# A change to a kernel

A Trainium2 kernel in raw Bass. Each change is traced through the code before it is run; then its result is given, and at the end why.

## The inputs

From the reference program:

~~~python
D_MODEL = 1024
BATCH = 1
SEQ = 256
DEPTH = 2
CHUNK = 64
Q_BLOCK = 128
EPS = 1e-6
A_HEADS = 4
A_QK_DIM = 32
A_V_DIM = 64
B_HEADS = 6
B_DIM = 64
CONV_WIDTH = 4
C_HEADS = 6
C_Q_LORA = 192
C_KV_LORA = 128
C_NOPE = 64
C_ROPE = 32
C_V_DIM = 64
ROPE_THETA = 10000.0
D_MIX = A_HEADS * A_V_DIM + B_HEADS * B_DIM + C_HEADS * C_V_DIM
IN_SIZES = (A_HEADS * A_QK_DIM, A_HEADS * A_QK_DIM, A_HEADS * A_QK_DIM, A_HEADS * A_QK_DIM, A_HEADS * A_V_DIM,
            B_HEADS * B_DIM, B_HEADS * B_DIM, B_HEADS * B_DIM, B_HEADS * B_DIM, B_HEADS, B_HEADS,
            C_Q_LORA, C_KV_LORA, C_ROPE)
IN_WIDTH = sum(IN_SIZES)
D_FF = 3584
N_EXPERTS = 8
TOP_K = 2
EXPERT_BLOCK = 256
kernel_name = "hybrid_hymba_diff_mlstm_mla_moe_block"
~~~

The reference program's inputs, by name, type and shape:

~~~text
x: float32 [1, 256, 1024]
c: float32 [1, 1024]
positions: int32 [1, 256]
w_ada: float32 [2, 2, 1024, 3072]
b_ada: float32 [2, 2, 3072]
g_norm: float32 [2, 4, 1024]
w_in: float32 [2, 1024, 2668]
w_out: float32 [2, 1024, 1024]
lam_q1: float32 [2, 32]
lam_k1: float32 [2, 32]
lam_q2: float32 [2, 32]
lam_k2: float32 [2, 32]
g_diff: float32 [2, 64]
w_conv: float32 [2, 4, 768]
b_conv: float32 [2, 768]
b_igate: float32 [2, 6]
b_fgate: float32 [2, 6]
g_mlstm: float32 [2, 384]
g_q_lat: float32 [2, 192]
g_kv_lat: float32 [2, 128]
w_uq: float32 [2, 192, 576]
w_ukv: float32 [2, 128, 768]
w_gate_d: float32 [1, 1024, 3584]
w_up_d: float32 [1, 1024, 3584]
w_down_d: float32 [1, 3584, 1024]
w_router: float32 [1, 1024, 8]
b_router: float32 [1, 8]
w_gate_e: float32 [1, 8, 1024, 3584]
w_up_e: float32 [1, 8, 1024, 3584]
w_down_e: float32 [1, 8, 3584, 1024]
~~~

## The kernel

This version passes the check below. Parts that the changes do not touch are left out, as marked.

~~~python
from contextlib import ExitStack
import numpy as np
import concourse.bass as bass
from concourse import mybir
F32 = mybir.dt.float32
F32R = mybir.dt.float32r
I32 = mybir.dt.int32
U32 = mybir.dt.uint32
ALU = mybir.AluOpType
ACT = mybir.ActivationFunctionType
AX = mybir.AxisListType
P = 128
T, D, L = 256, 1024, 2
TB = T // P
KD = D // P
CHUNK, EPS = 64, 1e-6
AH, AQ, AV = 4, 32, 64
BH, BD, CW = 6, 64, 4
CH, CQL, CKV, CN, CR, CV = 6, 192, 128, 64, 32, 64
FF, NE = 3584, 8
# ... lines 21 to 27 left out
SLOTS, SW = 7, 256
FT = FF // P
STAGES = FT // 2
EARLY = SLOTS - D // SW
USES = 3 * STAGES
# ... lines 33 to 35 left out
HI = 3
WIDE = 192
SLOTS_E = 2 * SLOTS
C_ID, C_TRI, C_CAUS, C_MU, C_MK, C_IOTA, C_ROT, C_FREQ, C_SEL, C_END = 0, 128, 256, 384, 512, 640, 1152, 1184, 1185, 1193
PAIRS = 2 * T
# ... lines 41 to 62 left out
def weight_uses():
# ... lines 64 to 79 left out
    for s in range(STAGES):
# ... lines 81 to 83 left out
        uses.append(("down", 0, s))
# ... lines 85 to 88 left out
def expert_uses():
    uses = []
    for s in range(STAGES):
        uses += [("gu", s, 0), ("gu", s, 1)]
        if s:
            uses.append(("down", s - 1))
    return uses + [("down", STAGES - 1)]
def pack_weights(inputs):
# ... lines 97 to 101 left out
    for kind, a, b in weight_uses():
# ... lines 103 to 108 left out
        elif kind == "down":
# ... lines 110 to 113 left out
def pack_experts(inputs):
    uses = expert_uses()
    out = np.empty((NE, len(uses), P, KD * SW), np.float32)
    tall = {k: inputs[f"w_{k}_e"][0].reshape(NE, KD, P, STAGES, SW) for k in ("gate", "up")}
    flat = inputs["w_down_e"][0].reshape(NE, STAGES, 2, P, D)
    for i, (kind, s, *half) in enumerate(uses):
        if kind == "down":
            out[:, i].reshape(NE, P, 2, D)[...] = flat[:, s].transpose(0, 2, 1, 3)
        else:
            for g, name in enumerate(("gate", "up")):
                k = slice(half[0] * KD // 2, (half[0] + 1) * KD // 2)
# ... lines 125 to 183 left out
def build(nc, ap, out, ypairs):
# ... lines 185 to 188 left out
    expert_at = {u: i for i, u in enumerate(expert_list)}
    assert len(expert_list) == USES and USES % SLOTS_E == 0
# ... lines 191 to 196 left out
    with ExitStack() as ctx:
        def sb(name, shape, dt=F32):
            return ctx.enter_context(nc.sbuf_tensor(name, shape, dt))
        def ps(name, shape):
            return ctx.enter_context(nc.psum_tensor(name, shape, F32))
        def sem(name):
            return ctx.enter_context(nc.semaphore(name))
# ... lines 204 to 211 left out
        with nc.sbuf_tensor("ring_parts", [P, SLOTS, KD * SW], F32R) as ring_parts:
# ... lines 213 to 216 left out
        with nc.sbuf_tensor("scr_parts", [P, KD * T], F32R) as scr_parts:
            pass
        scr = sb("scr", [P, KD, T])
        with nc.sbuf_tensor("h_parts", [P, 2, KD, T], F32R) as h_parts:
            pass
        tok = sb("tok", [P, TB, D])
        mixT = sb("mixT", [P, KD, T])
        con = sb("con", [P, C_END])
# ... lines 225 to 238 stand in the diff
        lam_in = sb("lam_in", [AQ, 4, L])
        lam_pr = sb("lam_pr", [AQ, 2, L])
        lam_e = sb("lam_e", [P, 2, L])
        lam_v = sb("lam_v", [P, L, 2])
# ... lines 243 to 263 left out
        with nc.sbuf_tensor("parts", [P, ARENA], F32R) as parts:
# ... lines 265 to 319 left out
        h_hi, h_lo = h_parts[:, 0, :, :], h_parts[:, 1, :, :]
# ... lines 321 to 324 left out
        sel = cut_parts("ffn", TB, PAIRS)
        cut("ffn", KD * SW - TB * PAIRS)
        w_hi_e = [scr_parts[:, :], parts[:, 0:KD * SW], cut_parts("ffn", KD * SW)]
        assert len(w_hi_e) == HI
        x_hi, x_lo = ([h_parts[:, i, :, j * P:(j + 1) * P] for j in range(TB)] for i in range(2))
# ... lines 330 to 334 left out
        xs = cut("ffn", KD * PAIRS + PAIRS)
# ... lines 336 to 345 left out
        zero8 = cut("route", NE)
        slot = cut("route", 2 * TB)
        msq = cut("route", TB)
        rstd = cut("route", TB)
# ... lines 350 to 356 stand in the diff
        y2 = tok
        ring_at = top["ffn"]
        ring_e = [ring[:, (n_before + i) % SLOTS, :, :] for i in range(SLOTS)] + [cut("ffn", KD, SW) for _ in range(SLOTS_E - SLOTS)]
        w_lo_e = [ring_parts[:, (n_before + i) % SLOTS, :] for i in range(SLOTS)]
        w_lo_e += [parts[:, ring_at + i * KD * SW:ring_at + (i + 1) * KD * SW] for i in range(SLOTS_E - SLOTS)]
# ... lines 362 to 366 left out
        iota = con[:, C_IOTA:C_IOTA + PAIRS]
# ... lines 368 to 382 left out
        params = [(prow[a:b, i, :], src) for i, rows_ in enumerate((rows1, rows2)) for a, b, src in rows_]
# ... lines 384 to 398 left out
        landed_e = [sem(f"landed_e{i}") for i in range(SLOTS_E)]
# ... lines 400 to 444 left out
        gu_full = sem("gu_full")
        silu_done = sem("silu_done")
        act_ready = sem("act_ready")
# ... lines 448 to 452 left out
        hlo_ready = sem("hlo_ready")
        table_ready = sem("table_ready")
        sel_ready = sem("sel_ready")
        xg_full = sem("xg_full")
# ... lines 457 to 462 stand in the diff
        end_full = sem("end_full")
        y1_scaled = sem("y1_scaled")
        y_summed = sem("y_summed")
        ysq_ready = sem("ysq_ready")
        msq_ready = sem("msq_ready")
        end_rstd = sem("end_rstd")
        conv_hi = sem("conv_hi")
        conv_lo = sem("conv_lo")
        x_split = sem("x_split")
        hi_used = sem("hi_used")
# ... lines 473 to 481 left out
        KINDS = ("gate", "up", "down")
        def dense_use(kind, s):
            return 3 * s + KINDS.index(kind)
        def split_free(d):
            s, kind = divmod(d - SPLITS, 3)
            return (down_done if kind == 2 else gu_full), 2 * s + 2
        def split_after(t):
            s = t // 2 + 1
            if s == STAGES:
                return []
            return [dense_use("down", s)] if t % 2 else [dense_use("gate", s), dense_use("up", s)]
# ... lines 493 to 496 left out
        def experts(eng, name, emit, first_variant=128):
# ... lines 498 to 504 left out
            with nc.body(label("next"), valid_engines=own):
                eng.reg_add(turn, turn, 1)
                eng.br_lt(turn, NE, on_true=label("pick"), on_false=label("done"))
# ... lines 508 to 524 left out
            nc.switch_bb(label("done"))
        def blocks(n):
            return [(j, min(P, n - j * P)) for j in range((n + P - 1) // P)]
        def gate_up_of(m, u):
            w = SW if m > 32 else P
            if m == P:
                return PG[:, u % 2, 0:w], PG[:, u % 2, w:2 * w], slice(0, P), w
            return PG[0:P // 2, u % 2, 0:w], PG[P // 2:P, u % 2, 0:w], slice(P // 2, P), w
# ... lines 533 to 537 left out
        def units(n):
            bl = blocks(n)
            return [(s * len(bl) + j, s, j, m) for s in range(STAGES) for j, m in bl]
# ... lines 541 to 546 left out
        def at_unit(e, n, u):
            return e * FT + (FT + (u + 1) * (2 // len(blocks(n))))
        def at_own(e, n, u):
            return e * FT + (u + 1) * (2 // len(blocks(n)))
        def turns(n):
            bl = [(j, m) for j, m in blocks(n)]
            return [(i, j, m) for i, (j, m) in enumerate(sorted(bl, key=lambda x: x[1]))]
# ... lines 554 to 563 left out
        def _(sp):
# ... lines 565 to 573 left out
            for u, (kind, a, b) in enumerate(uses):
                if u >= SLOTS:
                    sp.wait_ge(*last_reader(*uses[u - SLOTS]))
# ... lines 577 to 582 left out
                src = ap["weights"][0:1, at:at + P * n].rearrange("o (p c) -> p (o c)", p=P)
                if n < KD * SW:
                    src = src.rearrange("p (k c) -> p k c", k=KD)
                at += P * n
                sp.dma_start(slot, src).then_inc(landed[slot_of[u]], 16)
            def expert_use(i, e):
                slot = ring_e[i % SLOTS_E].rearrange("p k c -> p (k c)")
                src = ap["experts"][bass.ds(e * (USES * P) + i * P, P), :]
                sp.dma_start(slot, src).then_inc(landed_e[i % SLOTS_E], 16)
            def last_use(i, e):
                kind, s = expert_list[(i - SLOTS_E) % USES][0:2]
                return down_done if kind == "down" else gu_full, e * FT + ((FT if i >= SLOTS_E else 0) + 2 * s + 2)
            for i in range(EARLY):
                sp.wait_ge(*last_reader(*uses[n_before - SLOTS + i]))
                expert_use(i, 0)
            sp.wait_ge(y_full, 3)
            with sp.Fori(0, NE - 1) as e:
                for i in range(EARLY, USES):
                    sp.wait_ge(*last_use(i, e))
                    expert_use(i, e)
                for i in range(EARLY):
                    sp.wait_ge(*last_use(i, e + 1))
                    expert_use(i, e + 1)
# ... lines 606 to 611 stand in the diff
            sp.wait_ge(out_done, 16 * TB)
        @block.tensor
        def _(pe):
            mm = nc.tensor.matmul
# ... lines 616 to 633 left out
            def stats(kind, n, q):
# ... lines 635 to 645 left out
                for b in range(TB):
                    last = mm(bank[:, b:b + 1], s4[:, b * P:(b + 1) * P], ones[:, 0:1], start=True, stop=True)
# ... lines 648 to 651 left out
                for b in range(TB):
                    last = mm(bank[:, b * P:(b + 1) * P], ones[:, :], diag[:, b, :], start=True, stop=True)
# ... lines 654 to 679 left out
            def split_product(out_, w, x, c, first, last):
                c = slice(c, c + P)
# ... lines 682 to 696 left out
            def down_tile(t):
                d = dense_use("down", t // 2)
                pe.wait_ge(split_lo, d + 1)
                for k in range(KD):
                    last = split_product(Yk[:, k, :], d % SPLITS, (act_hi[:, t % 2, :], act_lo[:, t % 2, :]),
                                         t % 2 * D + k * P, t == 0 and k % 2 == 0, t == FT - 1)
                return last
            def mixer(l):
# ... lines 705 to 726 left out
                def a_unit(h, b):
# ... lines 728 to 730 left out
                    r = slice(AQ * h, AQ * (h + 1))
# ... lines 732 to 838 left out
                for i in range(4):
                    bank = take_sc((("rot", i), l))
                    src = qall[CN:CN + CR, 2 * i:2 * i + 2, :].rearrange("p h t -> p (h t)") if i < 3 else zT[CN:CN + CR, :]
                    n = 2 * T if i < 3 else T
                    mm(bank[CN:CN + CR, 0:n], rot, src, start=True, stop=True).then_inc(sc_full, 1)
# ... lines 844 to 888 left out
                for h in range(BH):
# ... lines 890 to 897 left out
                    r = slice(BD * (h % 2), BD * (h % 2) + BD)
# ... lines 899 to 944 left out
                for c in range(D // SW):
                    s = slot("out", c)
                    for j in range(2):
                        for k in range(KD):
                            last = mm(Yk[:, 2 * c + j, :], ring[:, s, k, j * P:(j + 1) * P], mixT[:, k, :],
# ... lines 950 to 974 left out
            for t in range(FT + 1):
                if t < FT:
                    if t >= 2:
                        pe.wait_ge(act_ready, t - 1)
                    gu_tile(t).then_inc(gu_full, 1)
                if t == 3:
                    ada_columns(ADA_DENSE)
                if t >= 1:
                    pe.wait_ge(act_ready, t)
# ... lines 984 to 1005 left out
            for b in range(TB):
                last = mm(bank[:, b * NE:(b + 1) * NE], s4[:, b * P:(b + 1) * P], strip_sum, start=True, stop=True)
# ... lines 1008 to 1020 left out
            for k in range(KD):
                f = slice(k * P, (k + 1) * P)
# ... lines 1023 to 1028 left out
            pe.sem_inc(ye_ready, 2)
            def landed_unit(e, *unit):
                i = expert_at[unit]
                pe.wait_ge(landed_e[i % SLOTS_E], e * (16 * USES // SLOTS_E) + 16 * (i // SLOTS_E + 1))
                return ring_e[i % SLOTS_E].rearrange("p k c -> p (k c)")
            def turn(e, n, u, m):
                pe.wait_ge(act_ready, at_unit(e, n, u))
                if u >= 2:
                    pe.wait_ge(at_ready, at_own(e, n, u - 2))
                r, width = gate_up_of(m, u)[2:]
                for f in range(width // P):
                    last = mm(tr[u % 2][:, f * P:(f + 1) * P], actK[r, u % 2, f * P:(f + 1) * P], ident[r, :],
                              start=True, stop=True)
                last.then_inc(tp_full, 2 // len(blocks(n)))
            def expert_whole(e, n):
                def gate_up(s):
# ... lines 1045 to 1050 stand in the diff
                        for i in range(P // n):
                            last = mm(bank[i * n:(i + 1) * n, 0:width], xe[:, k, 0:n],
                                      w[k // 4][:, k % 4, i * width:(i + 1) * width], start=(k == 0), stop=(k == KD - 1))
                    last.then_inc(gu_full, 2)
                def down(s):
                    w = landed_unit(e, "down", s).rearrange("p (f c) -> p f c", f=2)
                    pe.wait_ge(at_ready, at_own(e, n, s))
                    if s == 0:
                        pe.wait_ge(ye_ready, e * 2 + 2)
                    for f in range(2):
                        for o, c, width in outputs(0, n):
                            last = mm(o, actT[:, s % 2, f, 0:n], w[:, f, c:c + width],
                                      start=(s == 0 and f == 0), stop=(s == STAGES - 1 and f == 1))
                    last.then_inc(down_done, 2)
                for i in range(STAGES + 2):
                    if i < STAGES:
                        gate_up(i)
                    if 1 <= i <= STAGES:
# ... lines 1069 to 1085 stand in the diff
                        for k in range(KD // 2):
# ... lines 1087 to 1092 stand in the diff
                            last = mm(bank[:, 0:n], lo[:, k, i // 2, i % 2, :], h_parts[:, 0, h * KD // 2 + k, 0:n],
                                      start=False, stop=(h == 1 and k == KD // 2 - 1), skip_group_check=True)
                    if h == 1:
                        last.then_inc(gu_full, 2)
                def down_rest(s):
                    w = landed_unit(e, "down", s).rearrange("p (f c) -> p f c", f=2)
                    pe.wait_ge(act_ready, e * FT + FT + 2 * s + 2)
                    if s == 0:
                        pe.wait_ge(ye_ready, e * 2 + 2)
                    for f in range(2):
                        for o, c, width in outputs(1, n - P):
                            last = mm(o, wide_act[:, f, P:n], w[:, f, c:c + width],
                                      start=(s == 0 and f == 0), stop=(s == STAGES - 1 and f == 1))
                    last.then_inc(down_done, 1)
                def down_part(s, a, w, opens=False, closes=False):
                    w = w.rearrange("p (f c) -> p f c", f=2)
                    for f in range(2):
                        for o, c, width in outputs(0, P):
                            last = mm(o, a[:, s % 2, f, :], w[:, f, c:c + width],
                                      start=(opens and s == 0 and f == 0), stop=(closes and s == STAGES - 1 and f == 1))
                    return last
                def down(s):
                    q = expert_at["down", s]
                    hi_ready(e, q)
                    pe.wait_ge(at_ready, e * FT + 2 * s + 2)
                    down_part(s, at_hi, w_hi_e[q % HI], opens=True)
# ... lines 1119 to 1136 stand in the diff
                step = 2 // len(bl)
                def gate_up_part(s, h, x, w, opens=False, closes=False):
                    w = w.rearrange("p (k c) -> p k c", k=KD // 2)
                    for i, j, m in bl:
                        bank = PG[:, (s * len(bl) + i) % 2, :]
                        for k in range(KD // 2):
                            last = mm(bank, x[j][:, h * KD // 2 + k, :], w[:, k, :],
                                      start=(opens and k == 0), stop=(closes and k == KD // 2 - 1))
# ... lines 1145 to 1166 stand in the diff
                        u = s * len(bl) + i
                        for f in range(2):
                            for o, c, width in outputs(j, m):
                                last = mm(o, a[:, u % 2, f, :], w[:, f, c:c + width],
                                          start=(opens and s == 0 and f == 0), stop=(closes and s == STAGES - 1 and f == 1))
                        if closes:
                            last.then_inc(down_done, step)
                    return last
                def down(s):
                    q = expert_at["down", s]
                    if s == 0:
                        pe.wait_ge(ye_ready, e * 2 + 2)
                    hi_ready(e, q)
                    pe.wait_ge(at_ready, at_own(e, n, s * len(bl) + len(bl) - 1))
                    down_part(s, at_hi, w_hi_e[q % HI], opens=True)
                    down_part(s, at_lo, w_hi_e[q % HI]).then_inc(hi_used, 1)
                    lo_ready(e, q)
                    down_part(s, at_hi, w_lo_e[q % SLOTS_E], closes=True)
                for s in range(STAGES + 1):
                    if s < STAGES:
                        gate_up(s)
                    if s:
                        down(s - 1)
                    if s < STAGES:
                        for i, j, m in bl:
                            turn(e, n, s * len(bl) + i, m)
            def expert(e, n):
                pe.wait_ge(xe_ready, e + 1)
# ... lines 1195 to 1207 left out
        def _(act_e):
# ... lines 1209 to 1236 left out
            def mixer(l):
# ... lines 1238 to 1339 left out
                run(mixT[:, 0:2, :], bank.rearrange("p (a t) -> p a t", a=2), ACT.Copy, scale=gd[:, l:l + 1]).then_inc(free, 1)
                bank, free = tr_item("mt3")
                run(mixT[:, 6:8, :], bank.rearrange("p (a t) -> p a t", a=2), ACT.Copy).then_inc(free, 1)
            ae.dma_start(con[:, :], ap["consts"]).then_inc(x_in, 16)
            ae.dma_start(tok[:, :, :], ap["x"][0].rearrange("(b p) d -> p b d", p=P)).then_inc(x_in, 16)
            with nc.allow_non_contiguous_dma(reason="a few hundred single parameters, once"):
                for dst, src in params:
                    ae.dma_start(dst, src).then_inc(param_in, 16)
# ... lines 1348 to 1376 left out
            for i in range(2):
                k = slice(i * KD // 2, (i + 1) * KD // 2)
# ... lines 1379 to 1382 left out
            for t in range(FT):
                ae.wait_ge(gu_full, t + 1)
                if t >= 2:
                    ae.wait_ge(act_ready, t - 1)
# ... lines 1387 to 1391 left out
            squares_post(1, down_done, FT)
# ... lines 1393 to 1406 left out
            for k in range(0, KD, 2):
                ae.wait_ge(xg_full, k + 1)
                run(xs[:, k * PAIRS:(k + 1) * PAIRS], xg_banks[k], ACT.Copy).then_inc(xs_ready, 1)
            for b in range(TB):
                ae.sem_inc(y_stored[b], 16)
            ae.wait_ge(table_ready, 1)
            ae.wait_ge(xs_ready, KD)
            def silu(e, n, u, m):
                gate, up, r, width = gate_up_of(m, u)
                ae.wait_ge(gu_full, at_unit(e, n, u))
# ... lines 1417 to 1425 stand in the diff
            def turned_hi(e, n, u, m):
                ae.wait_ge(tp_full, at_own(e, n, u))
                if u >= 2:
                    ae.wait_ge(down_done, at_unit(e, n, u - 2))
                run(at_hi[:, u % 2, :, 0:m], turned_of(m, u), ACT.Copy).then_inc(athi_ready, 2 // len(blocks(n)))
# ... lines 1431 to 1437 stand in the diff
                def evict(s):
                    ae.wait_ge(gu_full, e * FT + FT + 2 * s + 2)
                    for i, pair in enumerate((PG, TRB)):
                        last = run(wide_lo[:, 2 * i:2 * i + 2, 0:n], pair[:, :, n:2 * n], ACT.Copy)
                    last.then_inc(low_copied, 1)
                    ae.wait_ge(act_ready, e * FT + FT + 2 * s + 1)
# ... lines 1444 to 1451 stand in the diff
                    elif s < STAGES - 1:
                        weights_hi(e, expert_at["gu", s + 1, 0])
                    evict(s)
                    if 0 < s < STAGES - 1:
                        weights_hi(e, expert_at["gu", s + 1, 1])
                    weights_hi(e, expert_at["down", s])
# ... lines 1458 to 1465 stand in the diff
                    while done < min(3 * s + 5, USES):
                        weights_hi(e, done)
                        done += 1
                    for i, j, m in bl:
                        turned_hi(e, n, s * len(bl) + i, m)
                    if done < USES:
                        weights_hi(e, done)
                        done += 1
# ... lines 1474 to 1479 stand in the diff
                for j, m in blocks(n):
                    for piece, c, width in outputs(j, m):
                        if c < D // 2:
                            last = run(yeK[0:m, j, c:c + width], piece, ACT.Copy)
                last.then_inc(ye_ready, 1)
                ae.wait_ge(ye_ready, e * 2 + 4)
                start = ae.value_load(first[0:1, bass.ds(e, 1)], min_val=0, max_val=PAIRS)
                for j, m in blocks(n):
# ... lines 1488 to 1493 stand in the diff
                run(y1[:, b, :], y1[:, b, :], ACT.Copy, scale=gt2[:, b, 0:1]).then_inc(y1_scaled, 1)
            for b in range(TB):
                ae.wait_ge(y_summed, b + 1)
                run(mixT[:, 4 * b:4 * b + 4, :].rearrange("p k t -> p (k t)"), y2[:, b, :], ACT.Square,
                    accum_out=msq[:, b:b + 1]).then_inc(ysq_ready, 1)
        @block.vector
        def _(ve):
# ... lines 1501 to 1515 left out
            def mean(kind, n):
                bank, free = tr_item(kind, n, "partial")
                V.tensor_copy(s4[:, :], bank[:, 0:T]).then_inc(free, 1)
# ... lines 1519 to 1521 left out
                for b in range(TB):
                    last = V.tensor_scalar(diag[:, b, :], ident, root_[:, b:b + 1], None, ALU.mult)
# ... lines 1524 to 1545 left out
            def ada(third):
# ... lines 1547 to 1551 left out
                m = slice(g * KD, (g + 1) * KD)
# ... lines 1553 to 1561 left out
            def mixer(l):
# ... lines 1563 to 1632 left out
                G = slice(0, BH)
                zero = scr[G, 7, :]
                mark(V.scalar_tensor_tensor(g_f[G, :], g_f[G, :], 0.0, g_e[G, :], ALU.min, ALU.subtract))
                settle()
                mark(V.tensor_tensor_scan(g_b[G, :], g_f[G, :], zero, 0.0, ALU.add, ALU.add))
                settle()
                mark(V.tensor_tensor(g_a[G, :], g_i[G, :], g_b[G, :], ALU.subtract))
# ... lines 1640 to 1644 left out
                V.tensor_scalar(g_m[G, :], g_m[G, :], -1.0, None, ALU.mult).then_inc(gates_ready, 1)
# ... lines 1646 to 1748 left out
                V.tensor_copy(mixT[:, 5, :], bank[:, T:2 * T]).then_inc(free, 1)
# ... lines 1750 to 1787 left out
            for l in range(L):
                mark(V.tensor_tensor(lam_v[:, l, 1:2], lam_e[:, 1, l:l + 1], lam_e[:, 0, l:l + 1], ALU.subtract))
# ... lines 1790 to 1801 left out
            def split(d):
                ve.wait_ge(split_hi, d + 1)
                V.tensor_tensor(w_lo[d % SPLITS],
                                ring[:, slot_of[slot_of_dense(d)], :, :].rearrange("p k c -> p (k c)"),
                                w_hi[d % SPLITS].bitcast(F32), ALU.subtract).then_inc(split_lo, 1)
            for i in range(2):
                k = slice(i * KD // 2, (i + 1) * KD // 2)
                ve.wait_ge(h_hi_ready, i + 1)
                V.tensor_tensor(h_lo[:, k, :], hT[:, k, :], h_hi[:, k, :].bitcast(F32), ALU.subtract).then_inc(h_lo_ready, 1)
            for d in range(3):
                split(d)
            for t in range(FT):
# ... lines 1814 to 1820 left out
                V.tensor_tensor(act_lo[:, t % 2, :], act[:, t % 2, :], act_hi[:, t % 2, :].bitcast(F32),
                                ALU.subtract).then_inc(act_ready, 1)
# ... lines 1823 to 1832 left out
            V.tensor_copy(s4[:, :], bank[:, 0:T]).then_inc(free, 1)
# ... lines 1834 to 1843 left out
            V.tensor_tensor(gt2[:, :, 0:1], mx8[:, :, 1:2], mx8[:, :, 0:1], ALU.subtract).then_inc(gap_ready, 1)
# ... lines 1845 to 1852 left out
            for q in range(4):
                o = slice((q % 2) * 512, (q % 2 + 1) * 512)
                ve.wait_ge(htok_ready, q + 1)
                V.tensor_tensor(htok_lo[:, q // 2, o], Y[:, q, :], htok_hi[:, q // 2, o].bitcast(F32),
                                ALU.subtract).then_inc(hlo_ready, 1)
# ... lines 1858 to 1862 left out
            mark(V.tensor_tensor(upto, upto, total, ALU.subtract))
# ... lines 1864 to 1884 left out
            ve.sem_inc(table_ready, 1)
# ... lines 1886 to 1892 left out
            for k in range(1, KD, 2):
                ve.wait_ge(xg_full, k + 1)
                V.tensor_copy(xs[:, k * PAIRS:(k + 1) * PAIRS], xg_banks[k]).then_inc(xs_ready, 1)
            def gated(e, n, u, m):
                gate, up, r, width = gate_up_of(m, u)
                ve.wait_ge(silu_done, at_unit(e, n, u))
                V.tensor_tensor(actK[r, u % 2, 0:width], up, sgK[r, u % 2, 0:width],
                                ALU.mult).then_inc(act_ready, 2 // len(blocks(n)))
            def weights_lo(e, q):
                ve.wait_ge(conv_hi, e * USES + q + 1)
                V.tensor_tensor(w_lo_e[q % SLOTS_E], ring_e[q % SLOTS_E].rearrange("p k c -> p (k c)"),
                                w_hi_e[q % HI].bitcast(F32), ALU.subtract).then_inc(conv_lo, 1)
            def turned_lo(e, n, u, m):
# ... lines 1906 to 1908 left out
                V.tensor_tensor(at_lo[:, u % 2, :, 0:m], turned_of(m, u), at_hi[:, u % 2, :, 0:m].bitcast(F32),
                                ALU.subtract).then_inc(at_ready, 2 // len(blocks(n)))
            def turned_whole(e, n, u, m):
                ve.wait_ge(tp_full, at_own(e, n, u))
# ... lines 1913 to 1930 stand in the diff
                        ve.wait_ge(at_ready, e * FT + 2 * s)
                    for f, pair in enumerate((PG, TRB)):
                        last = V.tensor_tensor(wide_gu[:, f, :, 0:n], pair[:, :, 0:n], wide_lo[:, 2 * f:2 * f + 2, 0:n], ALU.add)
                    last.then_inc(act_ready, 1)
                    ve.wait_ge(silu_done, e * FT + FT + 2 * s + 2)
                    V.tensor_tensor(wide_act[:, :, 0:n], wide_act[:, :, 0:n], wide_gu[:, :, 0, 0:n],
                                    ALU.mult).then_inc(act_ready, 1)
                    ve.wait_ge(athi_ready, e * FT + 2 * s + 2)
                    V.tensor_tensor(at_lo[:, s % 2, :, :], wide_act[:, :, 0:P], at_hi[:, s % 2, :, :].bitcast(F32),
                                    ALU.subtract).then_inc(at_ready, 2)
                def down_lo(s):
                    ve.wait_ge(down_done, e * FT + FT + 2 * s + 1)
                    weights_lo(e, expert_at["down", s])
                for q in range(HI):
                    weights_lo(e, q)
                for s in range(STAGES):
                    if s == 0:
                        weights_lo(e, expert_at["gu", 1, 1])
                    else:
                        down_lo(s - 1)
                        if s < STAGES - 1:
                            weights_lo(e, expert_at["gu", s + 1, 0])
                    gated_wide(s)
                    if 0 < s < STAGES - 1:
                        weights_lo(e, expert_at["gu", s + 1, 1])
# ... lines 1956 to 1968 stand in the diff
                for s in range(STAGES):
                    for i, j, m in bl:
                        gated(e, n, s * len(bl) + i, m)
                    while done < min(3 * s + 5, USES):
                        weights_lo(e, done)
                        done += 1
                    for i, j, m in bl:
                        turned_lo(e, n, s * len(bl) + i, m)
                    if done < USES:
                        weights_lo(e, done)
# ... lines 1979 to 1984 stand in the diff
                for j, m in blocks(n):
                    for piece, c, width in outputs(j, m):
# ... lines 1987 to 1992 stand in the diff
            for b in range(TB):
                ve.wait_ge(y1_scaled, b + 1)
                ve.wait_ge(y_back[b], 32)
                V.scalar_tensor_tensor(y2[:, b, :], y2[:, b, :], gt2[:, b, 3:4], y1[:, b, :], ALU.mult,
# ... lines 1997 to 2013 left out
        def _(po):
            G = nc.gpsimd
            def roots(name, n):
                G.tensor_tensor(rs[:, MS[name], 0:n], ms[:, MS[name], 0:n], half[:, 0:n], ALU.pow).then_inc(rstd_ready, 1)
            def norm_roots(kind, n):
                po.wait_ge(*tr_done(kind, n, "total"))
                G.tensor_tensor(root_[:, :], meps[:, :], half[:, 0:TB], ALU.pow).then_inc(rstd_ready, 1)
            def update(n):
                for k in range(KD // 2):
                    po.wait_ge(upd_ready, KD * n + k + 1)
                    G.tensor_tensor(xT[:, k, :], xT[:, k, :], scr[:, k, :], ALU.add).then_inc(x_upd, 1)
            def mixer(l):
                for b in range(TB):
                    po.wait_ge(*pj_done(f"lat{b}", l))
                G.tensor_copy(latn[:, :, 320:352], lat[:, :, LATW - CR:LATW]).then_inc(kr_ready, 1)
                po.wait_ge(mean_ready, 3 * l + 1)
                po.wait_ge(kr_ready, l + 1)
                roots(("c", l), 4)
                R = slice(CN, CN + CR)
                cs = cos[R, :].rearrange("p (o t) -> p o t", o=1)
                po.wait_ge(*pj_done("uq1", l))
                po.wait_ge(*pj_done("uq2", l))
                po.wait_ge(rope_set, 2)
                po.wait_ge(rstd_ready, RS[("c", l)] + 1)
                G.tensor_tensor(qcos[R, 0:CH, :], qall[R, :, :], cs.to_broadcast([CR, CH, T]), ALU.mult).then_inc(qcos_ready, 1)
                G.tensor_tensor(qcos[R, CH, :], zT[R, :], cos[R, :], ALU.mult).then_inc(qcos_ready, 1)
                po.wait_ge(*sc_done("rot", 3, l))
                po.wait_ge(qcos_ready, 2 * (l + 1))
                G.tensor_copy(kall[R, :, :], kro[R, :].rearrange("p (o t) -> p o t", o=1).to_broadcast([CR, CH, T])).then_inc(rope_done, 1)
                po.wait_ge(obt_tanh, l + 1)
                po.wait_ge(rope_done, l + 1)
                G.tensor_scalar(obt, obt, 1.0, 0.5, ALU.add, ALU.mult).then_inc(obt_ready, 1)
                po.wait_ge(mean_ready, 3 * l + 2)
                roots(("a", l), 8)
                po.wait_ge(mean_ready, 3 * l + 3)
                roots(("b", l), 12)
            G.memset(ones[:, :], 1.0).then_inc(const_set, 1)
            G.memset(half[:, :], -0.5).then_inc(const_set, 1)
            G.memset(ccol[:, :, :], 0.0).then_inc(const_set, 1)
            G.memset(wr[:, :, NE:32], 0.0).then_inc(const_set, 1)
            po.wait_ge(const_set, 4)
# ... lines 2055 to 2063 left out
            po.wait_ge(y_full, 3)
            G.memset(xs[:, KD * PAIRS:], 0.0).then_inc(pad_zero, 1)
            po.wait_ge(pad_zero, 1)
            po.wait_ge(xs_ready, KD)
            po.wait_ge(table_ready, 1)
            with po.Fori(0, NE) as e:
# ... lines 2070 to 2076 stand in the diff
            for b in range(TB):
                po.wait_ge(y_stored[b], 16 * NE + 16)
            for b in range(TB):
                for c, to in enumerate((y1, y2)):
                    po.indirect_dma_start(to[:, b, :], None, ypairs[0:PAIRS, :],
                                          bass.IndirectOffsetOnAxis(row_of[:, 2 * b + c:2 * b + c + 1], 0)).then_inc(y_back[b], 16)
            for b in range(TB):
                po.wait_ge(msq_ready, b + 1)
                G.tensor_tensor(rstd[:, b:b + 1], msq[:, b:b + 1], half[:, 0:1], ALU.pow).then_inc(end_rstd, 1)
# ... lines 2086 to 2088 left out
def kernel(**inputs):
# ... lines 2090 to 2100 left out
    ypairs = nc.dram_tensor("ypairs", (PAIRS + T, D), F32, kind="Internal").ap()
# ... lines 2102 to 2104 left out
~~~

## The check

Each version is built for the chip and then run in the instruction-level simulator with its race detector on. The run must end, and the outputs must be finite and agree with the reference within bounds. A version can fail by a data race, a semaphore race, a deadlock, NaN or inf, wrong values, a read of memory that it has not written, or a refusal by the build. The simulator fills memory that was never written with NaN and refuses most reads of bytes that still belong to an earlier tile. The race detector takes semaphore waits and drains, with what follows from them, as order. Queue order serves between TensorE's matmuls and transposes, except in the row-tile case below; on another engine it does not order a compute instruction's write after an earlier compute instruction's read, whatever the distance. It also counts as data races, when nothing orders them, two engines on one PSUM bank and 32-partition quadrant, reads included; two matmuls from different row tiles of one tiling mode into one bank and quadrant; and two Pool instructions in which different Q7 cores both read or both write the same 16 partitions, the cores being counted from each operand's start partition. A wait on an engine's compute instruction covers its earlier compute instructions. Most reads of SBUF or PSUM bytes last written under another tensor's name are refused, padding included.

## Change 1, to the kernel above

~~~diff
--- before.py
+++ after.py
@@ -225,14 +225,15 @@
         ones = sb("ones", [P, P])
         pcol = sb("pcol", [P, 2, P])
         ccol = sb("ccol", [P, KD, 32])
-        s4 = sb("s4", [P, T])
+        strip = sb("strip", [P, 2 * T])
+        s4 = strip[:, 0:T]
         with nc.sbuf_tensor("arow_parts", [P, 2 * SW], F32R) as arow_parts:
             pass
         arow = sb("arow", [P, 2, SW])
         prow = arow[:, :, 0:P]
         meps = sb("meps", [P, TB])
         root_ = sb("root_", [P, TB])
-        diag = sb("diag", [P, TB, P])
+        diag = strip[:, T:2 * T].rearrange("p (b t) -> p b t", b=TB)
         mod = sb("mod", [P, 2 * L, 24])
         gs = sb("gs", [P, 2 * L, KD])
         gg = sb("gg", [P, 2 * L, KD])
@@ -350,7 +351,7 @@
         wide_lo = con[:, C_TRI:C_TRI + 4 * WIDE].rearrange("p (b t) -> p b t", b=4)
         wide_gu = shaped(rope[:, 0:4 * WIDE], 2, 2, WIDE)
         wide_act = wide_gu[:, :, 1, :]
-        xe = mixT
+        xe = strip[:, :].rearrange("p (k t) -> p k t", k=KD)
         yeK = hT.rearrange("p k t -> p (k t)").rearrange("p (b d) -> p b d", b=TB)
         htok_hi, htok_lo = (h_parts[:, i, :, :].rearrange("p k t -> p (k t)").rearrange("p (b d) -> p b d", b=TB) for i in range(2))
         y1 = scr.rearrange("p k t -> p (k t)").rearrange("p (b d) -> p b d", b=TB)
@@ -457,6 +458,8 @@
         xs_ready = sem("xs_ready")
         pad_zero = sem("pad_zero")
         xe_ready = sem("xe_ready")
+        xr_ready = sem("xr_ready")
+        x_rest = sem("x_rest")
         y_stored = [sem(f"y_stored{i}") for i in range(TB)]
         y_back = [sem(f"y_back{i}") for i in range(TB)]
         diag8_ready = sem("diag8_ready")
@@ -606,6 +609,9 @@
             for i in range(EARLY, USES):
                 sp.wait_ge(*last_use(i, NE - 1))
                 expert_use(i, NE - 1)
+            for i in range(HI):
+                sp.wait_ge(*last_use(i, NE))
+                sp.sem_inc(landed_e[i], 16)
             for b in range(TB):
                 sp.wait_ge(out_ready, b + 1)
                 sp.dma_start(out[0][b * P:(b + 1) * P, :], y1[:, b, :]).then_inc(out_done, 16)
@@ -1045,6 +1051,10 @@
                     w = [landed_unit(e, "gu", s, h).rearrange("p (k c) -> p k c", k=KD // 2) for h in range(2)]
                     if s >= 2:
                         pe.wait_ge(act_ready, at_unit(e, n, s - 2))
+                    if s < 2:
+                        hi_ready(e, s + 1)
+                    if s == 1:
+                        pe.sem_inc(hi_used, USES)
                     bank = PG[:, s % 2, :]
                     width = gate_up_of(n, s)[3]
                     for k in range(KD):
@@ -1069,17 +1079,15 @@
                         turn(e, n, i - 1, n)
                     if i >= 2:
                         down(i - 2)
-                pe.sem_inc(hi_used, USES)
             def hi_ready(e, q):
                 pe.wait_ge(conv_hi, e * USES + q + 1)
             def lo_ready(e, q):
                 pe.wait_ge(conv_lo, e * USES + q + 1)
             def expert_wide(e, n):
                 banks = [PG[:, 0, :], PG[:, 1, :], tr[0], tr[1]]
-                def gate_up_half(s, h):
+                def gate_up_high(s, h):
                     q = expert_at["gu", s, h]
                     hi = w_hi_e[q % HI].rearrange("p (k g f c) -> p k f g c", k=KD // 2, g=2, f=2)
-                    lo = w_lo_e[q % SLOTS_E].rearrange("p (k g f c) -> p k f g c", k=KD // 2, g=2, f=2)
                     hi_ready(e, q)
                     for i, bank in enumerate(banks):
                         both = bank[:, 0:2 * n].rearrange("p (v t) -> p v t", v=2)
@@ -1087,6 +1095,9 @@
                             last = mm(both, hi[:, k, i // 2, i % 2, :], h_parts[:, :, h * KD // 2 + k, 0:n],
                                       start=(h == 0 and k == 0), stop=False, skip_group_check=True)
                     last.then_inc(hi_used, 1)
+                def gate_up_low(s, h):
+                    q = expert_at["gu", s, h]
+                    lo = w_lo_e[q % SLOTS_E].rearrange("p (k g f c) -> p k f g c", k=KD // 2, g=2, f=2)
                     lo_ready(e, q)
                     for i, bank in enumerate(banks):
                         for k in range(KD // 2):
@@ -1119,18 +1130,21 @@
                     down_part(s, at_lo, w_hi_e[q % HI]).then_inc(hi_used, 1)
                     lo_ready(e, q)
                     down_part(s, at_hi, w_lo_e[q % SLOTS_E], closes=True).then_inc(down_done, 1)
-                pe.wait_ge(x_split, e * 4 + 4)
-                for s in range(STAGES + 1):
+                pe.wait_ge(x_split, e * 4 + 6)
+                gate_up_high(0, 0)
+                gate_up_high(0, 1)
+                gate_up_low(0, 0)
+                gate_up_low(0, 1)
+                for s in range(1, STAGES + 1):
                     if s < STAGES:
-                        if s:
-                            pe.wait_ge(act_ready, e * FT + FT + 2 * s - 1)
-                        gate_up_half(s, 0)
-                    if s:
-                        down_rest(s - 1)
+                        pe.wait_ge(act_ready, e * FT + FT + 2 * s - 1)
+                        gate_up_high(s, 0)
+                        gate_up_low(s, 0)
+                    down_rest(s - 1)
                     if s < STAGES:
-                        gate_up_half(s, 1)
-                    if s:
-                        down(s - 1)
+                        gate_up_high(s, 1)
+                        gate_up_low(s, 1)
+                    down(s - 1)
                 pe.sem_inc(tp_full, FT)
             def expert_split(e, n):
                 bl = turns(n)
@@ -1145,22 +1159,32 @@
                         if closes:
                             last.then_inc(gu_full, step)
                     return last
+                def gate_up_high(s, h):
+                    q = expert_at["gu", s, h]
+                    hi_ready(e, q)
+                    gate_up_part(s, h, x_hi, w_hi_e[q % HI], opens=(h == 0))
+                    gate_up_part(s, h, x_lo, w_hi_e[q % HI]).then_inc(hi_used, 1)
+                def gate_up_low(s, h):
+                    q = expert_at["gu", s, h]
+                    lo_ready(e, q)
+                    gate_up_part(s, h, x_hi, w_lo_e[q % SLOTS_E], closes=(h == 1))
                 def gate_up(s):
                     for i, j, m in bl:
                         u = s * len(bl) + i
                         if u >= 2:
                             pe.wait_ge(act_ready, at_unit(e, n, u - 2))
-                    for h in range(2):
-                        q = expert_at["gu", s, h]
-                        hi_ready(e, q)
-                        if s == 0 and h == 0:
-                            pe.wait_ge(x_split, e * 4 + 2)
-                        gate_up_part(s, h, x_hi, w_hi_e[q % HI], opens=(h == 0))
-                        if s == 0 and h == 0:
-                            pe.wait_ge(x_split, e * 4 + 4)
-                        gate_up_part(s, h, x_lo, w_hi_e[q % HI]).then_inc(hi_used, 1)
-                        lo_ready(e, q)
-                        gate_up_part(s, h, x_hi, w_lo_e[q % SLOTS_E], closes=(h == 1))
+                    if s == 0:
+                        pe.wait_ge(x_split, e * 4 + 6)
+                        if n > WIDE:
+                            pe.wait_ge(x_rest, e * 2 + 2)
+                        gate_up_high(s, 0)
+                        gate_up_high(s, 1)
+                        gate_up_low(s, 0)
+                    else:
+                        gate_up_high(s, 0)
+                        gate_up_low(s, 0)
+                        gate_up_high(s, 1)
+                    gate_up_low(s, 1)
                 def down_part(s, a, w, opens=False, closes=False):
                     w = w.rearrange("p (f c) -> p f c", f=2)
                     for i, j, m in bl:
@@ -1417,9 +1441,9 @@
                 if u >= 2:
                     ae.wait_ge(act_ready, at_unit(e, n, u - 2))
                 run(sgK[r, u % 2, 0:width], gate, ACT.Silu).then_inc(silu_done, 2 // len(blocks(n)))
-            def weights_hi(e, q):
+            def weights_hi(e, q, not_first=True):
                 ae.wait_ge(landed_e[q % SLOTS_E], e * (16 * USES // SLOTS_E) + 16 * (q // SLOTS_E + 1))
-                if q >= HI:
+                if q >= HI or not_first:
                     ae.wait_ge(hi_used, e * USES + (q - HI + 1))
                     ae.wait_ge(conv_lo, e * USES + (q - HI + 1))
                 run(w_hi_e[q % HI], ring_e[q % SLOTS_E].rearrange("p k c -> p (k c)"), ACT.Copy).then_inc(conv_hi, 1)
@@ -1431,7 +1455,7 @@
             def expert_whole(e, n):
                 for u, s, j, m in units(n):
                     silu(e, n, u, m)
-                ae.sem_inc(conv_hi, USES)
+                ae.sem_inc(conv_hi, USES - HI)
                 ae.sem_inc(athi_ready, FT)
                 ae.sem_inc(low_copied, STAGES)
             def expert_wide(e, n):
@@ -1444,8 +1468,6 @@
                     run(wide_gu[:, :, 0, 0:n], wide_gu[:, :, 0, 0:n], ACT.Silu).then_inc(silu_done, 2)
                     ae.wait_ge(act_ready, e * FT + FT + 2 * s + 2)
                     run(at_hi[:, s % 2, :, :], wide_act[:, :, 0:P], ACT.Copy).then_inc(athi_ready, 2)
-                for q in range(HI):
-                    weights_hi(e, q)
                 for s in range(STAGES):
                     if s == 0:
                         weights_hi(e, expert_at["gu", 1, 1])
@@ -1458,8 +1480,7 @@
             def expert_split(e, n):
                 bl = turns(n)
                 done = HI + 1
-                for q in range(done):
-                    weights_hi(e, q)
+                weights_hi(e, HI)
                 for s in range(STAGES):
                     for i, j, m in bl:
                         silu(e, n, s * len(bl) + i, m)
@@ -1474,6 +1495,8 @@
                 ae.sem_inc(low_copied, STAGES)
             def expert(e, n):
                 (expert_whole if n < P else expert_split if n % P == 0 else expert_wide)(e, n)
+                for q in range(HI):
+                    weights_hi(e + 1, q)
                 ae.wait_ge(down_done, e * FT + 2 * FT)
                 for b in range(TB):
                     ae.wait_ge(y_stored[b], e * 16 + 16)
@@ -1488,6 +1511,8 @@
                     ae.dma_start(ypairs[bass.ds(start + j * P, m), :], yeK[0:m, j, :]).then_inc(y_stored[j], 16)
                 if len(blocks(n)) == 1:
                     ae.sem_inc(y_stored[1], 16)
+            for q in range(HI):
+                weights_hi(0, q, not_first=False)
             experts(ae, "act", expert)
             for b in range(TB):
                 ae.wait_ge(y_back[b], 32)
@@ -1913,18 +1938,22 @@
                 if u >= 2:
                     ve.wait_ge(down_done, at_unit(e, n, u - 2))
                 V.tensor_copy(actT[:, u % 2, :, 0:m], turned_of(m, u)).then_inc(at_ready, 2 // len(blocks(n)))
+            def tokens_split(e):
+                ve.wait_ge(xr_ready, e + 1)
+                c = slice(0, WIDE)
+                V.tensor_copy(h_parts[:, 0, :, c], mixT[:, :, c]).then_inc(x_split, 2)
+                ve.wait_ge(x_split, e * 4 + 4)
+                V.tensor_tensor(h_parts[:, 1, :, c], mixT[:, :, c], h_parts[:, 0, :, c].bitcast(F32),
+                                ALU.subtract).then_inc(x_split, 2)
             def expert_whole(e, n):
+                ve.wait_ge(conv_hi, e * USES + HI)
+                ve.sem_inc(conv_lo, USES)
+                ve.sem_inc(x_rest, 2)
                 for u, s, j, m in units(n):
                     gated(e, n, u, m)
                     turned_whole(e, n, u, m)
-                ve.sem_inc(conv_lo, USES)
-                ve.sem_inc(x_split, 4)
             def expert_wide(e, n):
-                ve.wait_ge(xe_ready, e + 1)
-                V.tensor_copy(h_parts[:, 0, :, 0:n], xe[:, :, 0:n]).then_inc(x_split, 2)
-                ve.wait_ge(x_split, e * 4 + 2)
-                V.tensor_tensor(h_parts[:, 1, :, 0:n], xe[:, :, 0:n], h_parts[:, 0, :, 0:n].bitcast(F32),
-                                ALU.subtract).then_inc(x_split, 2)
+                ve.sem_inc(x_rest, 2)
                 def gated_wide(s):
                     ve.wait_ge(low_copied, e * STAGES + (s + 1))
                     if s:
@@ -1956,13 +1985,14 @@
                 down_lo(STAGES - 1)
             def expert_split(e, n):
                 bl = turns(n)
-                ve.wait_ge(xe_ready, e + 1)
-                for i, j, m in bl:
-                    V.tensor_copy(x_hi[j], xe[:, :, j * P:(j + 1) * P]).then_inc(x_split, 2 // len(bl))
-                ve.wait_ge(x_split, e * 4 + 2)
-                for i, j, m in bl:
-                    V.tensor_tensor(x_lo[j], xe[:, :, j * P:(j + 1) * P], x_hi[j].bitcast(F32),
-                                    ALU.subtract).then_inc(x_split, 2 // len(bl))
+                if n > WIDE:
+                    c = slice(WIDE, n)
+                    V.tensor_copy(h_parts[:, 0, :, c], mixT[:, :, c]).then_inc(x_rest, 1)
+                    ve.wait_ge(x_rest, e * 2 + 1)
+                    V.tensor_tensor(h_parts[:, 1, :, c], mixT[:, :, c], h_parts[:, 0, :, c].bitcast(F32),
+                                    ALU.subtract).then_inc(x_rest, 1)
+                else:
+                    ve.sem_inc(x_rest, 2)
                 done = HI + 1
                 for q in range(done):
                     weights_lo(e, q)
@@ -1979,6 +2009,7 @@
                         done += 1
             def expert(e, n):
                 (expert_whole if n < P else expert_split if n % P == 0 else expert_wide)(e, n)
+                tokens_split(e + 1)
                 ve.wait_ge(down_done, e * FT + 2 * FT)
                 for b in range(TB):
                     ve.wait_ge(y_stored[b], e * 16 + 16)
@@ -1987,6 +2018,8 @@
                         if c >= D // 2:
                             last = V.tensor_copy(yeK[0:m, j, c:c + width], piece)
                 last.then_inc(ye_ready, 1)
+            ve.sem_inc(x_split, 2)
+            tokens_split(0)
             experts(ve, "dve", expert)
             def halves(banks):
                 return [(banks[i], slice(i * 512, (i + 1) * 512)) for i in range(2)]
@@ -2070,7 +2103,14 @@
                 start = po.value_load(first[0:1, bass.ds(e, 1)], min_val=0, max_val=PAIRS)
                 po.wait_ge(gu_full, e * FT + FT)
                 src = xs[:, bass.ds(start, KD * PAIRS)].rearrange("p (k s) -> p k s", k=KD)
-                G.tensor_copy(xe[:, :, :], src[:, :, 0:T]).then_inc(xe_ready, 1)
+                po.wait_ge(x_split, e * 4 + 2)
+                G.tensor_copy(xe, src[:, :, 0:P // 2]).then_inc(xe_ready, 1)
+                G.tensor_copy(mixT[:, :, :], src[:, :, 0:T]).then_inc(xr_ready, 1)
+            po.wait_ge(gu_full, FT * NE + FT)
+            po.wait_ge(x_split, 4 * NE + 2)
+            G.tensor_copy(mixT[:, :, :], xs[:, 0:KD * PAIRS].rearrange("p (k s) -> p k s", k=KD)[:, :, 0:T]).then_inc(xr_ready, 1)
+            po.wait_ge(x_split, 4 * NE + 6)
+            po.wait_ge(conv_hi, USES * NE + HI)
             po.wait_ge(down_done, FT * NE + FT)
             for k in range(KD):
                 G.tensor_scalar(diag8[:, k, :], ident, gg[:, 3, k:k + 1], None, ALU.mult).then_inc(diag8_ready, 1)
~~~

### Trace

1. Hunks in order.
- `s4` and `diag` become halves of `strip` [128, 512]; `xe` becomes `strip` viewed as [128, 8, 64] instead of `mixT`.
- New semaphores `xr_ready`, `x_rest`.
- SP: after the last expert, three `sem_inc(landed_e[i], 16)` behind `last_use(i, NE)`.
- PE `expert_whole`: `hi_ready(e, s + 1)` for s < 2; `sem_inc(hi_used, USES)` moves from the end to s == 1.
- PE wide and split: gate/up cut into high and low parts; waits `x_split >= 4e + 6`, `x_rest >= 2e + 2`.
- ACT: `weights_hi` for q = 0..2 moves to the end of the previous expert; whole adds `USES - HI` to `conv_hi`.
- DVE: `tokens_split(e + 1)` writes `h_parts[..., 0:192]` from `mixT` after each expert; early `sem_inc(conv_lo, USES)` in whole; seed `x_split` += 2.
- Pool: two copies per expert (`xe`, `mixT`), one extra `mixT` copy after the loop.

2. Constants. FT = 28, STAGES = 14, USES = 42, SLOTS_E = 14, EARLY = 7 − 4 = 3 = HI. Each `landed_e` gains 48 per expert. `xe` holds 512 / 8 = 64 columns, matching the source `src[:, :, 0:P // 2]`. `strip` has the bytes of `s4` plus `diag`, so space is unchanged. The variant sizes n are chosen in `experts`, left out; `P // n` and `gate_up_of` fit 32 and 64.

3. `x_split`. Seed 2; `tokens_split(0)` copy makes 4, its wait is `>= 4`, subtract makes 6. `tokens_split(e)` ends at 4e + 6, the PE wait. Pool trip e waits `4e + 2`, the end of `tokens_split(e − 1)`, which covers the read of `mixT[..., 0:192]`. Last: `tokens_split(8)` needs `xr_ready >= 9`, given by the extra copy behind `x_split >= 34`, and ends at 38 = `4 * NE + 6`. All increments come from one queue.

4. Is the read `mixT[:, :, 192:256]` in DVE `expert_split` ordered before Pool's next `mixT` write? Pool trip e + 1 waits `gu_full >= (e + 1) * FT + FT`, expert e's last gate/up; PE waited `x_rest >= 2e + 2` before its first. Closed. Its source was written before `xr_ready >= e + 1`, waited in `tokens_split(e)`. `x_rest` gains 2 per expert in all variants.

5. Does `tokens_split(e + 1)` overwrite `h_parts` under PE's reads for expert e? It waits `xr_ready >= e + 2`, raised by a Pool copy behind the same `gu_full` wait, which covers every gate/up matmul. For e = 0 the gather of tokens from `htok_hi`/`htok_lo` ends before `xs_ready >= KD`, which Pool waits. The n = 256 tail write follows `tokens_split(e)` on the queue and inherits its wait.

6. The two adjacent Pool copies both read `xs` from partition 0 over 128 partitions, so each core keeps its own 16. The previous Pool write of `mixT` is ordered through `xr_ready` and `x_split`. The `xe` write follows PE's reads through `gu_full`. Earlier `s4`/`diag` readers lie ahead of `table_ready` and `xs_ready`. The `Square` into `mixT` at the end needs order after `tokens_split(8)`: `y_summed` comes from later DVE instructions, which cover it.

7. `conv_hi` total: prefetch 3, then whole +39, or 39 copies. Per expert 42. After the loop 8·42 + 3, the Pool wait.

8. Prefetch `weights_hi(e + 1, q)`, q = 0..2, waits `landed_e[q] >= 48(e + 1) + 16`, `hi_used` and `conv_lo >= 42e + 40 + q`. For wide/split these are uses 39..41, same `w_hi_e` slots, all reachable before `tokens_split`. SP issues the load behind `last_use(q, e + 1)`, use (q − 14) % 42 = 28..30 of expert e, with value (e + 1)·28 + 2s + 2 = e·FT + FT + 2s + 2. For e + 1 = 8 the `sem_inc` lifts `landed_e[q]` from 384 to 400; the last DMA completed before the reader that `last_use` covers. No deadlock here.

9. Whole expert e: ACT's prefetch reads ring slots 0..2, which SP reloads at i = 14..16. The list runs gu00, gu01, gu10, gu11, down0, so use 2 is ("gu", 1, 0). i = 14, 15 wait `gu_full` of stage 0, i = 16 of stage 1. At s = 0 PE waits `hi_ready(e, 1)`: `conv_hi >= 42e + 2`, covering copies 0 and 1. At s = 1 it waits `42e + 3`, covering copy 2. Closed.

10. `hi_used` += 42 at s == 1 by the PE sequencer. In a whole expert PE never reads `w_hi_e`. Could it overtake earlier `then_inc(hi_used, 1)` of expert e − 1? PE first waits `xe_ready >= e + 1`, behind `gu_full` of expert e − 1's last gate/up only; the last downs' increments come later. At s == 1 PE has waited `conv_hi >= 42e + 3`; that copy waited `hi_used >= 42(e − 1) + 42`, all earlier increments. Closed, which explains the placement.

11. `conv_lo` += 42 early on DVE, behind `conv_hi >= 42e + 3`; that copy waited `conv_lo >= 42e`, so earlier increments are complete. For e = 0 there are none. ACT's `weights_hi(e + 1, q)` then overwrites `w_hi_e[q]`, last written by its own prefetch; order runs through `conv_hi` to DVE to `conv_lo`. Closed.

12. ACT `sem_inc(conv_hi, 39)` in whole: could it overtake the prefetch copies? It follows `silu` waits on `gu_full` from stage 1 on, behind `hi_ready(e, 2)`. Ordered.

13. First prefetch `weights_hi(0, q, not_first=False)` waits only `landed_e[q] >= 16`, as in the old code for q < HI, but now runs even before the variant pick, still after `table_ready` and `xs_ready >= KD`. `w_hi_e[0]` is `scr_parts`, `[1]` the start of `parts` where `sel` sits; the gather reading `sel` is covered by `xs_ready`. Most of the earlier users of `scr` are left out.

14. The dummy `weights_hi(8, 0)` writes `scr_parts`, under `y1`. Pool waits `conv_hi >= 339` before its indirect DMA into `y1`. Its source, slot 0, holds expert 7's use 28, or `w_lo` after wide/split, which wrote those bytes as `ring_parts`. `weights_lo` for q = 28..30 writes `w_lo_e[0..2]`, that is `ring_parts`, and no DMA rewrites them after expert 7, since SP only increments. If expert 7 is wide or split, ACT reads `ring`, bytes last written under `ring_parts`. `ring_parts` is allocated in a `with` whose body is left out, in the pattern of `scr_parts`: a freed tensor aliased by a second name. For a whole expert 7 the last write is the DMA under `ring`.

15. How many tokens reach expert 7? 512 pairs over 8 experts average 64; more than 64 selects n ≥ 128. The routing depends on data and the picker is left out; the existence of wide and 256 variants suggests skewed routing.

16. Weighing. Counts, waits and overwrites close. The riskiest access is the dummy `weights_hi(8, q)` reading `ring_e[0..2]`: ordered by `conv_lo`, but refused as another name's bytes whenever expert 7 takes a split or wide path. Against this, `down_rest` reads `ring` before `down_lo` on purpose, which shows the aliasing is live. The fault is conditional on expert 7 holding over 64 tokens, somewhat under even odds for drawn inputs. With expert 7 whole, nothing printed fails, so the forecast is a pass, with G the main alternative.

Verdict before the run: it passes the check (chance of passing: 57 in 100).

### Result

The version passed the check. It also gave the right result on a Trainium2 chip.

## Why change 1 passed

A near version failed with a semaphore race:

~~~text
SemaphoreRace: PE (I-6555) increments semaphore 205:hi_used from 126 to 168 and is not ordered after Activation (I-12595)'s wait for it >= 126, which can be met by PE (I-5787) (incremented it to 126) and also by this update: on hardware the wait may pass after either.
~~~

From that version to this one:

~~~diff
--- before.py
+++ after.py
@@ -1048,5 +1048,4 @@
                 last.then_inc(tp_full, 2 // len(blocks(n)))
             def expert_whole(e, n):
-                pe.sem_inc(hi_used, USES)
                 def gate_up(s):
                     w = [landed_unit(e, "gu", s, h).rearrange("p (k c) -> p k c", k=KD // 2) for h in range(2)]
@@ -1055,4 +1054,6 @@
                     if s < 2:
                         hi_ready(e, s + 1)
+                    if s == 1:
+                        pe.sem_inc(hi_used, USES)
                     bank = PG[:, s % 2, :]
                     width = gate_up_of(n, s)[3]
@@ -1946,4 +1947,5 @@
                                 ALU.subtract).then_inc(x_split, 2)
             def expert_whole(e, n):
+                ve.wait_ge(conv_hi, e * USES + HI)
                 ve.sem_inc(conv_lo, USES)
                 ve.sem_inc(x_rest, 2)
@@ -2105,5 +2107,7 @@
                 G.tensor_copy(xe, src[:, :, 0:P // 2]).then_inc(xe_ready, 1)
                 G.tensor_copy(mixT[:, :, :], src[:, :, 0:T]).then_inc(xr_ready, 1)
-            po.sem_inc(xr_ready, 1)
+            po.wait_ge(gu_full, FT * NE + FT)
+            po.wait_ge(x_split, 4 * NE + 2)
+            G.tensor_copy(mixT[:, :, :], xs[:, 0:KD * PAIRS].rearrange("p (k s) -> p k s", k=KD)[:, :, 0:T]).then_inc(xr_ready, 1)
             po.wait_ge(x_split, 4 * NE + 6)
             po.wait_ge(conv_hi, USES * NE + HI)
~~~

The weak place is the bulk increment that a whole expert adds to `hi_used`. ACT's prefetch `weights_hi(e + 1, q)`, q = 0..2, waits `hi_used >= 42e + 40 + q`. By the message's rule, it is a semaphore race when an increment could also meet a wait that an earlier increment meets, and is ordered neither after that wait nor after the increments that the wait counted.

The near version had `pe.sem_inc(hi_used, USES)` at the top of `expert_whole`. The step from 126 to 168 is 3·42 to 4·42, so expert 3 ran whole. The wait `>= 126` fits only the prefetch of q = 2 for expert 3 (3·42 + 2 − 3 + 1), likely I-12595. PE (I-5787) met it first, but nothing placed I-6555 after the wait or after the increments that it counted.

This version issues the increment under `if s == 1:`, after `hi_ready(e, s + 1)`, which waits `conv_hi >= 42e + 3`. That value comes from copy q = 2, issued behind ACT's wait `hi_used >= 42e`, so the increment follows all three waits. The added `ve.wait_ge(conv_hi, e * USES + HI)` orders `ve.sem_inc(conv_lo, USES)` the same way; its removal alone is not run.

Harm on a chip is unclear: the Trainium skill, "PSUM — Partial Sum Buffer", says a sequencer-only increment can fire while earlier matmuls are in flight, and the `xe_ready` wait before it is printed with a chain through `gu_full` of expert e − 1's gate/up only, not its last downs, as step 10 says.

The trace in hindsight. Steps 10 and 11 decided it: they tied both bulk increments to `conv_hi >= 42e + 3`. Step 10 argued overtaking of earlier increments, and order after those is enough too; the message's pair is the increment against ACT's wait, closed by the same chain.

Step 9 holds in "i = 14, 15 wait `gu_full` of stage 0, i = 16 of stage 1": `last_use` takes `expert_list[(i - SLOTS_E) % USES]`, uses 0, 1, 2, so the stages given are right.

Steps 6, 13, 14 and 15 rested on left-out lines. Step 14's refusal under `ring_parts` did not occur; whether expert 7 ran whole is not shown.

To carry over. When a variant skips work and makes up a semaphore's count with one `sem_inc`, and the consumer's waits move earlier, list every wait on that semaphore at or below the old value and find the chain that puts the `sem_inc` after each, or after the increments that it counted.
